# A change to a kernel

A Trainium2 kernel in Tile. Each change is traced through the code before it is run; then its result is given, and at the end why.

## The inputs

From the reference program:

~~~python
D_MODEL = 1024
BATCH = 1
SEQ = 512
DEPTH = 2
FOX_HEADS = 8
FOX_HEAD_DIM = 64
DIFF_HEADS = 4
DIFF_HEAD_DIM = 64
DIFF_V_DIM = 2 * DIFF_HEAD_DIM
FOX_WIDTH = FOX_HEADS * FOX_HEAD_DIM
DIFF_WIDTH = DIFF_HEADS * DIFF_V_DIM
MIX_WIDTH = FOX_WIDTH + DIFF_WIDTH
D_FF = 2816
Q_BLOCK = 128
ROPE_THETA = 10000.0
NORM_EPS = 1e-5
FFN_RES_WEIGHT = 0.5
IN_SPLITS = [FOX_WIDTH, FOX_WIDTH, FOX_WIDTH, FOX_HEADS,
             2 * DIFF_HEADS * DIFF_HEAD_DIM, 2 * DIFF_HEADS * DIFF_HEAD_DIM, DIFF_WIDTH]
IN_COLS = int(sum(IN_SPLITS))
IN_OFFSETS = [int(v) for v in np.cumsum(IN_SPLITS)[:-1]]
CHUNK = 64
RMS_EPS = 1e-6
M_HEADS = 4
M_HEAD_DIM = D_MODEL // 4
M_WIDTH = M_HEADS * M_HEAD_DIM
CONV_K = 4
P_GROUPS = 4
P_WINDOWS = (2, 4, 8, 16)
P_GROUP_DIM = D_MODEL // 4
P_WIDTH = P_GROUPS * P_GROUP_DIM
A_IN = 3 * M_WIDTH + 2 * M_HEADS + 2 * P_WIDTH
A_OUT_IN = M_WIDTH + P_WIDTH
C_HEADS = 8
QK_NOPE = 128
QK_ROPE = 64
QK_HEAD = QK_NOPE + QK_ROPE
V_HEAD = 128
def setup_inputs(seed=0):
    out = dict(first_inputs(seed))
    for name, value in second_inputs(seed + 1).items():
        if name != "x":
            out[name + "_2"] = value
    return out
def setup_inputs(seed=0):
    import zlib
    import numpy as np
    out = dict(_drawn_inputs(seed))
    spreads = {}
    factors = {'ffn1_norm': 3.072,
     'lambda_q2': 3.473,
     'diff_subln': 2.718,
     'ffn2_norm': 4.394,
     'a_norm_g_2': 2.756,
     'a_conv_b_2': 2.892,
     'a_head_norm_g_2': 7.653,
     'a_skip_2': 8.0,
     'c_norm_g_2': 8.0,
     'c_q_norm_g_2': 8.0,
     'c_kv_norm_g_2': 8.0,
     'c_qn_g_2': 8.0,
     'c_kn_g_2': 8.0}
    for name, (base, spread) in spreads.items():
        noise = np.random.default_rng([zlib.crc32(name.encode()), seed]).standard_normal(out[name].shape)
        drawn = base * np.exp(spread * noise) if base else spread * noise
        out[name] = __import__('jax').numpy.asarray(drawn.astype(out[name].dtype))
    for name, factor in factors.items():
        out[name] = (out[name] * factor).astype(out[name].dtype)
    return out
~~~

## The kernel

This version passes the check below. Parts that the changes do not touch are left out, as marked.

~~~python
import math
from contextlib import ExitStack
import numpy as np
import concourse.bass as bass
import concourse.tile as tile
from concourse import bass_utils, mybir
from concourse._compat import with_exitstack
F32 = mybir.dt.float32
F32R = mybir.dt.float32r
I32 = mybir.dt.int32
AF = mybir.ActivationFunctionType
ALU = mybir.AluOpType
ENG = mybir.EngineType
S = 512
D = 1024
KD = D // 128
DFF = 2816
KF = DFF // 128
KH = KF // 2
NB = S // 128
BIG = 1.0e30
TRI = [0, 512, 896, 1152]
TRI_N = 1280
WINDOWS = (2, 4, 8, 16)
TWO_PI = 2.0 * math.pi
class VecTable:
    def __init__(self):
        self.cols = {}
        self.items = []
        self.n = 0
    def add(self, name, n):
        self.cols[name] = self.n
        self.items.append(name)
        self.n += n
VT = VecTable()
# ... lines 36 to 52 left out
CONSTS = {}
_at = 0
for _n, _w in (
    ("ident", 128), ("maskT", 128), ("late", 128), ("chunk", 128), ("sel8", 8), ("sel16", 16), ("sel2", 4), ("rcnt", 4 * 16), ("cols", 8),
    ("tri", S), ("cos", S), ("sin", S), ("reset", S),
):
    CONSTS[_n] = (_at, _w)
    _at += _w
NCONST = _at
NSMALL = CONSTS["tri"][0]
def const_table():
    f = np.float32
    t = np.zeros((128, NCONST), f)
    def put(name, a, rows=128):
        o, w = CONSTS[name]
        t[:rows, o : o + w] = a
# ... lines 69 to 71 left out
    put("late", late)
    put("tri", np.concatenate([np.zeros((128, S - 128)), late], 1))
    put("chunk", np.where(p[None, :] // 64 > p[:, None] // 64, -BIG, 0.0))
    put("maskT", np.where(p[:, None] > p[None, :], -BIG, 0.0))
# ... lines 76 to 85 left out
    put("sel2", np.tile([1.0, 0.0, 0.0, 1.0], (128, 1)))
# ... lines 87 to 90 left out
    rc = np.ones((4, 16))
    for g, w in enumerate(WINDOWS):
        rc[g, : w - 1] = f(w) / np.arange(1, w)
    put("rcnt", rc.reshape(1, -1))
# ... lines 95 to 100 left out
PLAN = """
# ... lines 102 to 117 left out
PLAN_C = """
# ... lines 119 to 129 left out
class Weights:
    CH = 1024
    HF = 1024
    def __init__(self, nc, dram, raw_pool, pool):
        self.nc, self.dram, self.raw_pool, self.pool = nc, dram, raw_pool, pool
        self.blocks = []
        self.made = []
        self.at = 0
        self.loaded = 0
        self.halves = 0
        self.raw = {}
        self.hl = {}
        self.total = dram.shape[0] * self.CH
    def load_first(self):
        for c in range(2):
            t = self.raw_pool.tile([128, self.CH], F32, name=f"wr{c}", tag="wraw")
            self.raw[c] = t
            self.loaded += 1
            for s in self.pieces(c):
                self.nc.sync.dma_start(t[:, s], self.dram[c][:, s])
                yield
    def pieces(self, h):
        n = self.HF // 4 if h < 2 else self.HF
        return [slice(i, i + n) for i in range(0, self.HF, n)]
    def load_to(self, n):
        while self.loaded < min(n, self.dram.shape[0]):
            c = self.loaded
            t = self.raw_pool.tile([128, self.CH], F32, name=f"wr{c}", tag="wraw")
            self.nc.sync.dma_start(t, self.dram[c])
            self.raw[c] = t
            self.loaded += 1
    def split_to(self, n):
        per = self.CH // self.HF
        while self.halves < min(n, self.dram.shape[0] * per):
# ... lines 164 to 166 left out
            hi = self.pool.tile([128, self.HF], F32R, name=f"wh{h}", tag="whi")
            lo = self.pool.tile([128, self.HF], F32R, name=f"wl{h}", tag="wlo")
# ... lines 169 to 186 left out
        def get(k):
            o = start + k * width
            h, c = divmod(o, self.HF)
            assert c + width <= self.HF, (key, segs, c)
            hi, lo = self.hl[h]
            return hi[:, c : c + width], lo[:, c : c + width]
        return get
    def ahead(self):
        self.split_to(self.split_ahead)
@with_exitstack
def model(ctx: ExitStack, tc: tile.TileContext, a, out, weights_out, stop=None):
    nc = tc.nc
    V, A, G, PE = nc.vector, nc.scalar, nc.gpsimd, nc.tensor
    ctx.enter_context(tc.manual_schedule(engines={ENG.PE, ENG.SP}))
    cpool = ctx.enter_context(tc.tile_pool(name="cpool", bufs=1))
    gp = ctx.enter_context(tc.tile_pool(name="gp", bufs=1))
    wide = ctx.enter_context(tc.tile_pool(name="wide", bufs=1))
    rawp = ctx.enter_context(tc.tile_pool(name="rawp", bufs=3))
    wp = ctx.enter_context(tc.tile_pool(name="wp", bufs=3))
    ps_pool = ctx.enter_context(tc.tile_pool(name="psp", bufs=8, space=bass.MemoryType.PSUM))
    counter = [0]
    def nm(s):
        counter[0] += 1
        return f"{s}_{counter[0]}"
    NG = 61
    def T(s="t", w=S):
        return gp.tile([128, w], F32, name=nm(s), tag="g", bufs=NG)
    def R(s="r", w=S):
        return gp.tile([128, w], F32R, name=nm(s), tag="g", bufs=NG)
    def L(s, dt=F32):
        return gp.tile([128, TRI_N], dt, name=nm(s), tag="long", bufs=4)
    def C(s, w=8):
        return gp.tile([128, w], F32, name=nm(s), tag="col", bufs=40)
    def PS(s="ps"):
        return ps_pool.tile([128, S], F32, name=nm(s), tag="ps")
    def f(t):
        return t.bitcast(F32)
    vec = cpool.tile([128, VT.n], F32, name="vec")
    cst = cpool.tile([128, NSMALL], F32, name="cst")
    x = [cpool.tile([128, S], F32, name=f"x{k}") for k in range(KD)]
# ... lines 227 to 235 left out
    def const(name, rows=128):
        o, w = CONSTS[name]
        return cst[:rows, o : o + w]
    def col(name, k=0, rows=128):
        o = VT.cols[name] + k
        return vec[:rows, o : o + 1]
    def table(name):
        t = T(name)
        o, w = CONSTS[name]
        nc.sync.dma_start(t, a["consts"][:, o : o + w])
        return t
    ident = const("ident")
    ones = cpool.tile([128, 128], F32R, name="ones")
# ... lines 249 to 254 left out
    def act(out, in_, func, **kw):
        name = tables.get(func)
        if name is not None and name != loaded["set"]:
            by = A.preload_act_table_set(name).ins
            for i in loaded["users"]:
                order(by, i)
            loaded.update(set=name, by=by, users=[])
        ins = A.activation(out, in_, func, **kw).ins
        if name is not None:
            order(ins, loaded["by"])
            loaded["users"].append(ins)
        return ins
    def order(later, earlier):
        tc.add_manual_dep(later, earlier.name, mybir.DependencyInfo(mybir.DependencyClass.NoSync, mybir.DependencyReason.DATA), reason="table")
    start = []
    def mm3(ps, w, m, start, stop):
        PE.matmul(ps, w[0], m[0], start=start, stop=False)
        PE.matmul(ps, w[0], m[1], start=False, stop=False)
        PE.matmul(ps, w[1], m[0], start=False, stop=stop)
    def split(src, s="s", hi=None, lo=None, eng=V, heng=A):
        hi = R(s + "h") if hi is None else hi
        lo = R(s + "l") if lo is None else lo
        if heng is G:
            G.tensor_scalar(hi, src, 1.0, 1.0, ALU.mult, ALU.mult)
        else:
            act(hi, src, AF.Copy)
        eng.tensor_tensor(lo, src, f(hi), op=ALU.subtract)
        return hi, lo
    def colsums(ps, *srcs):
        for t in range(NB):
            for i, o in enumerate(srcs):
                PE.matmul(ps[:, t : t + 1], o[:, t * 128 : (t + 1) * 128], one_at(o), start=i == 0, stop=i == len(srcs) - 1)
        return ps[:, :NB]
    def one_at(o):
        b = o.base_partition()
        return f(ones[b : b + o.shape[0], 0:1])
    def rsqrt_cols(v):
        n = v.shape[-1]
        r, t = C("r", n), C("t", n)
        act(t, v, AF.Ln, scale=-2.0)
        act(r, t, AF.Exp, scale=-0.5)
        V.tensor_tensor(t, r, r, op=ALU.mult)
        V.tensor_tensor(t, t, v, op=ALU.mult)
        V.scalar_tensor_tensor(r, t, 1.5, r, op0=ALU.add, op1=ALU.mult)
        return r
    def half_mean(ps, n, eps):
        v = C("v", NB)
        V.tensor_scalar(v, ps, -0.5 / n, -0.5 * eps, ALU.mult, ALU.add)
        return v
    def spread(c):
        ps = PS("sp")
        for t in range(NB):
            PE.transpose(ps[:, t * 128 : (t + 1) * 128], c[:, t : t + 1].to_broadcast([128, 128]), ident)
        return ps
    class Norm:
        def __init__(self, gain, n, eps):
            self.gain, self.n, self.eps = gain, n, eps
            self.hl = []
            self.acc = None
        def add(self, src, k, square=True):
            hi, lo = R("nh"), R("nl")
            one = act(hi, src, AF.Copy, scale=self.gain(k))
            two = V.scalar_tensor_tensor(lo, src, self.gain(k), f(hi), op0=ALU.mult, op1=ALU.subtract).ins
            self.hl.append((hi, lo))
            if square:
                self.square(src, k)
            return one, two
        def square(self, src, k):
            sq = T("sq")
            act(sq, src, AF.Square)
            if self.acc is None:
                self.acc = sq
            else:
                eng = V if k == KD - 1 else G
                eng.tensor_tensor(self.acc, self.acc, sq, op=ALU.add)
        def squares(self):
            sq = [T("sq") for _ in range(KD)]
            for k in range(KD):
                act(sq[k], x[k], AF.Square)
                if k > 1:
                    (V if k % 2 else G).tensor_tensor(sq[k % 2], sq[k % 2], sq[k], op=ALU.add)
            V.tensor_tensor(sq[0], sq[0], sq[1], op=ALU.add)
            self.acc = sq[0]
        def sums(self):
            self.v = half_mean(colsums(PS("cs"), self.acc), self.n, self.eps)
            self.cols = rsqrt_cols(self.v)
        def finish(self):
            self.rstd = T("rstd")
            act(self.rstd, spread(self.cols), AF.Copy)
            return self.rstd
        def rc(self, t):
            return self.cols[:, t : t + 1]
    def mtile(blk, hl, ps=None, ks=None, first=True, last=True, nk=None):
        ps = PS("mt") if ps is None else ps
        ks = list(range(len(hl))) if ks is None else ks
        for i, k in enumerate(ks):
            mm3(ps, blk(k), hl[k], start=first and i == 0, stop=last and i == len(ks) - 1)
        return ps
    def pair_first(b0, b1, hl):
        p0, p1 = PS("pf"), PS("pf")
        n = len(hl)
        mtile(b0, hl, p0, range(n - 1), last=False)
        mtile(b1, hl, p1, range(n - 1), last=False)
        mtile(b0, hl, p0, [n - 1], first=False)
        mtile(b1, hl, p1, [n - 1], first=False)
        return p0, p1
    def pair_of_one(b, hl):
        ps = PS("pf"), PS("pf")
        for k, m in enumerate(hl):
            w = b(k)
            for i, p in enumerate(ps):
                mm3(p, [t[:, i * 128 : (i + 1) * 128] for t in w], m, start=k == 0, stop=k == len(hl) - 1)
        return ps
    def ffn(nrm, kgu, kdn, l, nxt):
        rst = [None]
        def weights(j):
            return ws.take((kgu, l), 0, KD, [(j * 128, 128)]), ws.take((kgu, l), 0, KD, [(DFF + j * 128, 128)])
        def hidden(pg, pu):
            z, u = T("z"), T("u")
            V.tensor_tensor(z, pg, rst[0], op=ALU.mult)
            act(z, z, AF.Silu)
            V.tensor_tensor(u, pu, rst[0], op=ALU.mult)
            V.tensor_tensor(u, z, u, op=ALU.mult)
            return split(u, "hid")
        def first_two():
            p0 = pair_of_one(ws.take((kgu, l), 0, KD, [(0, 128), (DFF, 128)]), nrm.hl)
            if nrm.acc is None:
                nrm.squares()
            b1 = weights(1)
            pg = mtile(b1[0], nrm.hl)
            nrm.sums()
            pu = mtile(b1[1], nrm.hl)
            rst[0] = nrm.finish()
            h = [hidden(*p0), hidden(pg, pu)]
            ws.ahead()
            return h
        def gate_up(j):
            b = weights(j)
            r = hidden(mtile(b[0], nrm.hl), mtile(b[1], nrm.hl))
            ws.ahead()
            return r
        def down(m, half, hid):
            b = ws.take((kdn, l), half * KH * 128, KH, [(m * 128, 128)])
            ps = mtile(b, hid)
            V.scalar_tensor_tensor(x[m], ps, 0.5, x[m], op0=ALU.mult, op1=ALU.add)
            if half == 1:
                nxt.add(x[m], m)
            ws.ahead()
        h0 = first_two()
        if l == 0 and kgu == "ffn1_w_gate_up":
            small_constants()
        h0 += [gate_up(j) for j in range(2, KH)]
        h1 = [gate_up(KH)]
        for m in range(KD):
            down(m, 0, h0)
        h1 += [gate_up(KH + j) for j in range(1, KH)]
        for m in range(KD):
            down(m, 1, h1)
    def vecgain(name):
        return lambda k: col(name, k)
    def finish_early():
        for k in range(KD):
            nc.sync.dma_start(out[:, k, :], x[k])
    def log_sigmoid(t, rows):
        e, w, d, r = T("lse"), T("lsw"), T("lsd"), T("lsr")
        e, w, d, r = e[:rows], w[:rows], d[:rows], r[:rows]
        V.scalar_tensor_tensor(e, t, -1.0, t, op0=ALU.mult, op1=ALU.max)
        act(e, e, AF.Exp, scale=-1.0)
        V.tensor_scalar(w, e, 1.0, None, ALU.add)
        V.scalar_tensor_tensor(d, w, -1.0, e, op0=ALU.add, op1=ALU.subtract)
        V.reciprocal(r, w)
        V.tensor_tensor(d, d, r, op=ALU.mult)
        act(w, w, AF.Ln)
        V.tensor_tensor(w, w, d, op=ALU.subtract)
        V.scalar_tensor_tensor(t, t, 0.0, w, op0=ALU.min, op1=ALU.subtract)
        return t
    def rotate(ps, cos, sin):
        t1, t2 = T("t1"), T("t2")
        for j in range(4):
            act(t2[32 * j : 32 * j + 32], ps[32 * (j ^ 1) : 32 * (j ^ 1) + 32], AF.Copy)
        V.tensor_tensor(t1, ps, cos, op=ALU.mult)
        G.tensor_tensor(t2, t2, sin, op=ALU.mult)
        V.tensor_tensor(t1, t1, t2, op=ALU.add)
        return t1
    NAT = [0, 128, 384, 768]
    GROUPS = [[0], [1], [2, 3]]
    class Attention:
        def __init__(self, comps, scale, v, dv, bias=None, mask=None, mask_r=None, lam=None):
            self.comps, self.scale, self.v, self.dv = comps, scale, v, dv
            self.bias, self.mask, self.mask_r, self.lam = bias, mask, mask_r, lam
            self.kscale = None
            self.P = []
            self.rs = []
        def scores(self, c):
            qk = self.comps[c]
            banks = {3: (PS("sc"), 0)}
            banks[2] = (PS("sc"), 0)
            p = PS("sc")
            banks[1], banks[0] = (p, 128), (p, 0)
            P = L("P")
            self.P.append(P)
            m, rs = C("m"), C("rs")
            self.rs.append(rs)
            for qb in range(NB):
                ps, o = banks[qb]
                n = (qb + 1) * 128
                for i, (q, k) in enumerate(qk):
                    PE.matmul(ps[:, o : o + n], q[:, qb * 128 : n], k[:, :n], start=i == 0, stop=i == len(qk) - 1 and self.mask_r is None)
                if self.mask_r is not None:
                    PE.matmul(ps[:, o + n - 128 : o + n], ident_r, self.mask_r, start=False, stop=True)
            for qb in range(NB):
                ps, o = banks[qb]
                n = (qb + 1) * 128
                s = ps[:, o : o + n]
                dst = P[:, NAT[qb] : NAT[qb] + n]
                mc, rc = m[:, qb : qb + 1], rs[:, qb : qb + 1]
                if self.kscale is None:
                    bias = self.bias[:, :n] if self.bias is not None else self.mask[:, S - n :]
                    V.tensor_tensor_reduce(dst, s, bias, -self.scale, 3.0e38, ALU.add, ALU.min, mc)
                    act(dst, dst, AF.Exp, bias=mc, scale=-1.0, accum_out=rc)
                else:
                    V.tensor_tensor_reduce(dst, s, self.kscale[:, :n], self.qscale(qb), -3.0e38, ALU.mult, ALU.max, mc)
                    V.tensor_scalar(mc, mc, -1.0, None, ALU.mult)
                    act(dst, dst, AF.Exp, bias=mc, accum_out=rc)
                V.reciprocal(rc, rc)
                if len(self.comps) == 1:
                    G.tensor_scalar(dst, dst, rc, 1.0, ALU.mult, ALU.mult)
                elif c == 1:
                    p0 = self.P[0][:, NAT[qb] : NAT[qb] + n]
                    G.tensor_scalar(dst, dst, rc, self.lam, ALU.mult, ALU.mult)
                    V.scalar_tensor_tensor(p0, p0, self.rs[0][:, qb : qb + 1], dst, op0=ALU.mult, op1=ALU.subtract)
        def transposes(self):
            P = self.P[0]
            self.PT = L("PTh", F32R), L("PTl", F32R)
            for grp in GROUPS:
                ps = PS("tr")
                o = 0
                for kb in grp:
                    for qb in range(kb, NB):
                        PE.transpose(ps[:, o : o + 128], P[:, NAT[qb] + kb * 128 : NAT[qb] + kb * 128 + 128], ident)
                        o += 128
                sl = slice(TRI[grp[0]], TRI[grp[0]] + o)
                split(ps[:, :o], hi=self.PT[0][:, sl], lo=self.PT[1][:, sl])
        def step(self, s):
            {"S": lambda: self.scores(0), "s": lambda: self.scores(1), "T": self.transposes, "P": self.pv, "Q": self.done2, "N": self.done3}[s]()
        def done2(self):
            pass
        def done3(self):
            pass
        def pv(self):
            ps = PS("pv")
            for kb in range(NB):
                sl = slice(TRI[kb], TRI[kb] + S - kb * 128)
                mm3(ps[: self.dv, kb * 128 :], self.v(kb), [t[:, sl] for t in self.PT], kb == 0, kb == NB - 1)
            self.o = ps
            self.done(ps)
    def thirds(q, k):
        return [(q[0], k[0]), (q[0], k[1]), (q[1], k[0])]
    def run_heads(heads, fills):
        prev = late = None
        for h, head in enumerate(heads):
            for c in range(len(head.comps)):
                head.scores(c)
                if c == 0:
                    if late is not None:
                        late.done2()
                    if prev is not None:
                        prev.transposes()
                for fn in fills[h][c]:
                    fn()
            if late is not None:
                late.done3()
            if prev is not None:
                prev.pv()
            for fn in fills[h][-1]:
                fn()
            late, prev = prev, head
        return late, prev
    lam_t = T("lam")
    nc.sync.dma_start(lam_t, a["lam"].rearrange("p a b -> p (a b)"))
    lam_s = cpool.tile([128, 4], F32, name="lam_s")
    lam_c = [cpool.tile([128, 1], F32, name=f"lam{l}") for l in range(2)]
    def lambdas():
        scr = T("lams")
        for i in range(4):
            V.tensor_tensor_reduce(scr[:, :64], lam_t[:, 128 * i : 128 * i + 64], lam_t[:, 128 * i + 64 : 128 * i + 128], 1.0, 0.0, ALU.mult, ALU.add, lam_s[:, i : i + 1])
        act(lam_s, lam_s, AF.Exp)
        for l in range(2):
            init = 0.8 - 0.6 * math.exp(-0.3 * l)
            V.scalar_tensor_tensor(lam_c[l], lam_s[:, 2 * l : 2 * l + 1], init, lam_s[:, 2 * l + 1 : 2 * l + 2], op0=ALU.add, op1=ALU.subtract)
    sel8 = cpool.tile([128, 8], F32R, name="sel8")
    ident_r = cpool.tile([128, 128], F32R, name="ident_r")
    sel16 = cpool.tile([128, 16], F32R, name="sel16")
    sel2 = cpool.tile([128, 4], F32R, name="sel2")
    chunk_r = cpool.tile([128, 128], F32R, name="chunk_r")
    late_r = cpool.tile([128, 128], F32R, name="late_r")
    def small_constants():
        for t, src in ((sel8, const("sel8")), (ident_r, ident), (sel16, const("sel16")), (sel2, const("sel2")), (chunk_r, const("chunk")), (late_r, const("late"))):
            one = act(t, src, AF.Copy)
            if start:
                order(one, start[0])
    def stacked_weights(src, n, at, name):
        w = T(name, KD * n).rearrange("p (k n) -> p k n", n=n)
        nc.sync.dma_start(w, src)
        m = at + n
        s = wide.tile([128, KD * m], F32R, name=nm(name), tag="stacked")
        G.memset(f(s), 0.0)
        s = s.rearrange("p (k n) -> p k n", n=m)
        split(w, hi=s[:, :, :n], lo=s[:, :, at:])
        return s
    def stacked(ps, w, n, at, hl, ks):
        for k in ks:
            hi, lo = hl[k]
            both = lambda: PE.matmul(ps[: at + n], w[:, k, :], hi, start=k == 0, stop=k == KD - 1)
            if k == 0:
                both()
            PE.matmul(ps[:n], w[:, k, :n], lo, start=False, stop=False)
            if k > 0:
                both()
    def residual(x_m, ps):
        V.tensor_tensor(x_m, ps, x_m, op=ALU.add)
    def mixer(nrm, l, nxt):
        key = ("w_in", l)
        lam_init = 0.8 - 0.6 * math.exp(-0.3 * l)
        fq, fk, dq, dk = [None] * 4, [None] * 4, [None] * 4, [None] * 4
        fv, dv = {}, {}
        o = [None] * KD
        st = {}
        gw = stacked_weights(a["ffw"][l], 8, 32, "ffw")
        st["tri"], cos, sin = table("tri"), table("cos"), table("sin")
        def blk(c0):
            return ws.take(key, 0, KD, [(c0, 128)])
        def halves(r):
            return slice(64 * r, 64 * r + 64), slice(64 - 64 * r, 128 - 64 * r)
        def operands(dst, i, z):
            if dst is fq or dst is dq:
                dst[i] = R("q"), R("q")
                for r in range(2):
                    own, other = halves(r)
                    split(z[own], hi=dst[i][r][own], lo=dst[i][r][other], eng=G, heng=A)
            else:
                dst[i] = R("k"), R("k"), R("kl")
                for r in range(2):
                    own, other = halves(r)
                    split(z[own], hi=dst[i][r][own], lo=dst[i][2][own], eng=G, heng=A)
                for r in range(2):
                    own, other = halves(r)
                    act(dst[i][r][other], z[own], AF.Copy)
        def pair(q, k, r):
            own, _ = halves(r)
            return [(q[r], k[r]), (q[r][own], k[2][own])]
        def plain(dst, i, ps):
            z = T("z")
            V.tensor_tensor(z, ps, st["rst"], op=ALU.mult)
            operands(dst, i, z)
        def rope(dst, i, ps):
            t = rotate(ps, st["cos"], st["sin"])
            return lambda: operands(dst, i, t)
        def project(dst, i, c0, evict):
            hold = {}
            def part(j):
                def go():
                    if j == 0:
                        hold["b"], hold["p"] = blk(c0), PS("mt")
                    mtile(hold["b"], nrm.hl, hold["p"], ks=(2 * j, 2 * j + 1), first=j == 0, last=j == 3)
                    if j == 3:
                        hold["later"] = evict(dst, i, hold["p"])
                        ws.ahead()
                return go
            return [part(j) for j in range(4)] + [lambda: hold["later"] and hold["later"]()]
        def stack(dst, t, i, ps):
            dst[t, i] = R("vs")
            s = dst[t, i].rearrange("p (h c d) -> p h c d", c=2, d=64)
            src = ps.rearrange("p (h d) -> p h d", d=64)
            act(s[:, :, 0], src, AF.Copy, scale=st["rc"](t))
            V.scalar_tensor_tensor(s[:, :, 1], src, st["rc"](t), f(s[:, :, 0]), op0=ALU.mult, op1=ALU.subtract)
        def apart(dst, t, i, ps):
            dst[t, i] = R("vs")
            hi, lo = dst[t, i][:, :256], dst[t, i][:, 256:]
            act(hi, ps, AF.Copy, scale=st["rc"](t))
            V.scalar_tensor_tensor(lo, ps, st["rc"](t), f(hi), op0=ALU.mult, op1=ALU.subtract)
        def values(dst, i, c0, evict):
            hold = {}
            def part(t):
                def go():
                    if t == 0:
                        hold["b"] = ws.take(key, 0, KD, [(c0 + 256 * i, 256)])
                    ps = PS("v")[:, :256]
                    for k in range(KD):
                        mm3(ps, [y[:, t * 128 : (t + 1) * 128] for y in nrm.hl[k]], hold["b"](k), k == 0, k == KD - 1)
                    evict(dst, t, i, ps)
                    if t % 2:
                        ws.ahead()
                return go
            return [part(t) for t in range(NB)]
        def gates(ps):
            t = T("ff")[:8]
            act(t, ps[32:40], AF.Copy)
            V.tensor_tensor(t, ps[:8], t, op=ALU.add)
            V.tensor_tensor(t, t, st["rst"][:8], op=ALU.mult)
            V.tensor_scalar(t, t, col(("forget_bias", l), 0, 8), None, ALU.add)
            log_sigmoid(t, 8)
            cum = T("cum")[:8]
            V.tensor_tensor_scan(cum, t, t, 0.0, ALU.add, ALU.bypass)
            cr = R("cr")
            G.memset(f(cr)[:40], 0.0)
            split(cum, hi=cr[0:8], lo=cr[32:40])
            st["cr"] = cr
        def fox_bias(h):
            ps = PS("cb")
            PE.matmul(ps, sel8[:40, h : h + 1].to_broadcast([40, 128]), st["cr"][:40], start=True, stop=True)
            nb = T("nb")
            act(nb, ps, AF.Copy)
            return nb
        class Fox(Attention):
            def __init__(self, h):
                self.h = h
                super().__init__([None], 0.125, None, 64, mask_r=late_r)
            def scores(self, c):
                i, r = divmod(self.h, 2)
                self.comps = [pair(fq[i], fk[i], r)]
                self.bias = fox_bias(self.h)
                super().scores(c)
            def pv(self):
                ps = PS("pv")
                n, c = divmod(self.h, 4)
                for kb in range(NB):
                    sl = slice(TRI[kb], TRI[kb] + S - kb * 128)
                    v, d = fv[kb, n][:, 128 * c : 128 * c + 128], ps[:, kb * 128 :]
                    both = lambda: PE.matmul(d, v, self.PT[0][:, sl], start=kb == 0, stop=kb == NB - 1)
                    if kb == 0:
                        both()
                    PE.matmul(d[:64], v[:, :64], self.PT[1][:, sl], start=False, stop=False)
                    if kb > 0:
                        both()
                i, r = divmod(self.h, 2)
                rows = slice(64 * r, 64 * r + 64)
                if r == 0:
                    o[i] = R("oh"), R("ol")
                t = T("fo")
                act(t[rows], ps[64:], AF.Copy)
                V.tensor_tensor(t[rows], ps[:64], t[rows], op=ALU.add)
                split(t[rows], hi=o[i][0][rows], lo=o[i][1][rows], eng=G)
        class Diff(Attention):
            def __init__(self, h):
                self.h = h
                super().__init__([None, None], 0.125, None, 128, mask=st["tri"], lam=lam_c[l])
            def scores(self, c):
                self.comps[c] = pair(dq[self.h], dk[self.h], c)
                n, r = divmod(self.h, 2)
                self.v = lambda kb: [dv[kb, n][:, at : at + 128] for at in (128 * r, 256 + 128 * r)]
                super().scores(c)
            def done(self, ps):
                self.y = T("dy")
                act(self.y, ps, AF.Copy)
                self.sq = T("dsq")
                act(self.sq, ps, AF.Square)
            def done2(self):
                self.r = rsqrt_cols(half_mean(colsums(PS("cs"), self.sq), 128, 1e-5))
            def done3(self):
                V.scalar_tensor_tensor(self.y, self.y, st["subln"], spread(self.r), op0=ALU.mult, op1=ALU.mult)
                o[4 + self.h] = split(self.y, "od")
        p0, p1 = pair_first(blk(0), blk(512), nrm.hl)
        pg = PS("ff")
        stacked(pg, gw, 8, 32, nrm.hl, range(4))
        nrm.sums()
        stacked(pg, gw, 8, 32, nrm.hl, range(4, KD))
        st["rst"] = nrm.finish()
        st["rc"] = nrm.rc
        gates(pg)
        plain(fq, 0, p0)
        plain(fk, 0, p1)
        if l == 0:
            lambdas()
        st["subln"] = C("subln", 1)
        V.tensor_scalar(st["subln"], col(("diff_subln", l)), 1.0 - lam_init, None, ALU.mult)
        st["cos"], st["sin"] = T("cosr"), T("sinr")
        V.tensor_tensor(st["cos"], cos, st["rst"], op=ALU.mult)
        V.tensor_tensor(st["sin"], sin, st["rst"], op=ALU.mult)
        def wout_a(m):
            def go():
                b = ws.take(("w_out", l), 0, 4, [(m * 128, 128)])
                residual(x[m], mtile(b, o[:4], ks=range(4)))
                ws.ahead()
            return go
        work, heads = {}, {}
        for i in range(2):
            work[f"fv{i}"] = values(fv, i, 1024, stack)
            work[f"dv{i}"] = values(dv, i, 2568, apart)
        for i in range(4):
            work[f"fq{i}"] = project(fq, i, 128 * i, plain)
            work[f"fk{i}"] = project(fk, i, 512 + 128 * i, plain)
            work[f"dq{i}"] = project(dq, i, 1544 + 128 * i, rope)
            work[f"dk{i}"] = project(dk, i, 2056 + 128 * i, rope)
            heads[f"D{i}"] = Diff(i)
        for h in range(8):
            heads[f"F{h}"] = Fox(h)
        for m in range(KD):
            work[f"w{m}"] = [wout_a(m)]
        for token in PLAN.split():
            name, _, i = token.partition(".")
            if name in heads:
                heads[name].step(i)
            else:
                work[name][int(i or 0)]()
        last = heads["D3"]
        blks = {}
        def part_b(m, ks, ps=None):
            if m not in blks:
                blks[m] = ws.take(("w_out", l), 512, 4, [(m * 128, 128)])
            b = blks[m]
            return mtile(lambda k: b(k - 4), o, ps, ks=ks, first=4 in ks, last=7 in ks)
        pss = [part_b(0, [4, 5, 6])]
        last.done2()
        pss += [part_b(m, [4, 5, 6]) for m in (1, 2)]
        last.done3()
        pss += [part_b(m, [4, 5, 6]) for m in (3, 4)]
        for m in range(KD):
            if m < 5:
                part_b(m, [7], pss[m])
            else:
                pss.append(part_b(m, [4, 5, 6, 7]))
            residual(x[m], pss[m])
            nxt.add(x[m], m)
            ws.ahead()
    class ChainedNorm(Norm):
        def __init__(self, g1, g2):
            super().__init__(g2, D, 1e-6)
            self.g1 = g1
            self.acc1 = None
        def add(self, src, k):
            sq = T("sq")
            act(sq, src, AF.Square)
            if self.acc1 is None:
                self.acc1 = sq
            else:
                G.tensor_tensor(self.acc1, self.acc1, sq, op=ALU.add)
            V.tensor_scalar(src, src, self.g1(k), None, ALU.mult)
            super().add(src, k)
        def sums(self):
            self.cols1 = rsqrt_cols(half_mean(colsums(PS("cs"), self.acc1), D, 1e-5))
            t = C("t", NB)
            V.tensor_tensor(t, self.cols1, self.cols1, op=ALU.mult)
            V.tensor_tensor(t, colsums(PS("cs"), self.acc), t, op=ALU.mult)
            self.cols = rsqrt_cols(half_mean(t, D, 1e-6))
            V.tensor_tensor(self.cols, self.cols, self.cols1, op=ALU.mult)
        def finish(self):
            r1 = T("rstd1")
            act(r1, spread(self.cols1), AF.Copy)
            for k in range(KD):
                G.tensor_tensor(x[k], x[k], r1, op=ALU.mult)
            return super().finish()
    def angles():
        cols = const("cols")
        pi = gp.tile([128, S], I32, name=nm("pos"), tag="g", bufs=NG)
        nc.sync.dma_start(pi, a["pos"][0].partition_broadcast(128))
        ang, k, kh = T("ang"), T("kk"), T("kh")
        V.tensor_copy(ang, pi)
        V.tensor_scalar(ang, ang, cols[:, 0:1], None, ALU.mult)
        magic = 12582912.0
        V.tensor_scalar(k, ang, 1.0 / TWO_PI, cols[:, 1:2], ALU.mult, ALU.add)
        V.tensor_scalar(k, k, magic, None, ALU.add)
        V.tensor_scalar(k, k, magic, None, ALU.subtract)
        V.tensor_scalar(kh, k, 1.0 / 4096.0, magic, ALU.mult, ALU.add)
        V.tensor_scalar(kh, kh, magic, 4096.0, ALU.subtract, ALU.mult)
        V.tensor_tensor(k, k, kh, op=ALU.subtract)
        c1 = math.floor(TWO_PI * 512) / 512
        c2 = math.floor((TWO_PI - c1) * 2.0**21) / 2.0**21
        c3 = TWO_PI - c1 - c2
        for c in (c1, c2, c3):
            for t in (kh, k):
                V.scalar_tensor_tensor(ang, t, -c, ang, op0=ALU.mult, op1=ALU.add)
        V.tensor_scalar(ang, ang, cols[:, 2:3], None, ALU.add)
        lim = float(np.nextafter(np.float32(math.pi), np.float32(0)))
        V.tensor_scalar(ang, ang, lim, -lim, ALU.min, ALU.max)
        act(ang, ang, AF.Sin)
        cos, sin = T("cosp"), T("sinp")
        for j in range(4):
            d, sn, cs = slice(32 * j, 32 * j + 32), slice(64 * (j // 2), 64 * (j // 2) + 32), slice(64 * (j // 2) + 32, 64 * (j // 2) + 64)
            act(cos[d], ang[cs], AF.Copy)
            act(sin[d], ang[sn], AF.Copy, scale=1.0 if j % 2 else -1.0)
        return cos, sin
    def layer_a(nrm, nxt):
        key = ("a_w_in_2", 0)
        st = {}
        yb, ya = [None] * KD, [None] * KD
        reset = table("reset")
        maskT_r = R("maskTr", 128)
        act(maskT_r, const("maskT"), AF.Copy)
        gw = stacked_weights(a["agw"], 48, 64, "agw")
        def blk(c0):
            return ws.take(key, 0, KD, [(c0, 128)])
        def scaled(ps, s):
            z = T(s)
            V.tensor_tensor(z, ps, st["rst"], op=ALU.mult)
            return z
        def pool_mix(i, ps):
            g = i // 2
            w = WINDOWS[g]
            xs = scaled(ps, "xp")
            s = xs
            for sh in (1, 2, 4, 8)[: g + 1]:
                t = T("pw")
                G.tensor_tensor(t[:, sh:], s[:, sh:], s[:, : S - sh], op=ALU.add)
                G.tensor_copy(t[:, :sh], s[:, :sh])
                s = t
            G.tensor_tensor(s[:, : w - 1], s[:, : w - 1], const("rcnt")[:, g * 16 : g * 16 + w - 1], op=ALU.mult)
# ... lines 862 to 864 left out
        def pool_out(g, mix, zs):
            for m in range(2):
                b = ws.take(("a_pool_w_2", (0, g)), 0, 2, [(m * 128, 128)])
                ps = mtile(b, mix[2 * g : 2 * g + 2])
                i = 2 * g + m
                V.scalar_tensor_tensor(zs[i], ps, col("a_pool_scale_2", i), zs[i], op0=ALU.mult, op1=ALU.mult)
                yb[i] = split(zs[i], "yb")
        def silu(ps, fn=AF.Silu):
            z = scaled(ps, "zs")
            act(z, z, fn)
            return z
# ... lines 876 to 882 left out
        p5 = mtile(blk(3080 + 5 * 128), nrm.hl)
        st["rst"] = nrm.finish()
        for i, p in ((6, p6), (7, p7), (4, p4), (5, p5)):
            mix[i] = pool_mix(i, p)
# ... lines 887 to 896 left out
        V.tensor_tensor(ig, ps[32:48], ig, op=ALU.add)
        V.tensor_tensor(lf, lf, st["rst"][:16], op=ALU.mult)
        V.tensor_scalar(lf, lf, col("b_f", 0, 16), None, ALU.add)
        V.tensor_tensor(ig, ig, st["rst"][:16], op=ALU.mult)
        V.tensor_scalar(ig, ig, col("b_i", 0, 16), None, ALU.add)
        log_sigmoid(lf, 16)
# ... lines 903 to 923 left out
        def head_x(h):
# ... lines 925 to 927 left out
            for i in (2 * h, 2 * h + 1):
                z = scaled(mtile(blk(i * 128), nrm.hl), "xm")
                hd.xm.append(split(z, "xm"))
                y = T("xc")
                act(y, z, AF.Identity, bias=col("a_conv_b_2", i), scale=col(("a_conv_w_2", 3), i))
                for j in range(1, 4):
                    V.scalar_tensor_tensor(y[:, j:], z[:, : S - j], col(("a_conv_w_2", 3 - j), i), y[:, j:], op0=ALU.mult, op1=ALU.add)
# ... lines 935 to 939 left out
        def head_qkv(hd):
            hd.q, hd.k, hd.v = [], [], []
            for dst, name in ((hd.q, "a_w_q_2"), (hd.k, "a_w_k_2")):
                for m in range(2):
                    b = ws.take((name, (0, hd.h)), 0, 2, [(m * 128, 128)])
                    dst.append(split(mtile(b, hd.xch), "qk"))
                ws.ahead()
            b = ws.take(("a_w_v_2", (0, hd.h)), 0, 2, [(0, 256)])
# ... lines 948 to 954 left out
        def head_scores(hd):
            h = hd.h
            W = L("W")
            hd.P = L("Ph", F32R), L("Pl", F32R)
            for sb in range(NB):
                n = S - sb * 128
                pb = PS("xb")
                r = h * 4 + sb
                PE.matmul(pb[:, :n], sel16[:48, r : r + 1].to_broadcast([48, 128]), xr[:48, sb * 128 :], start=True, stop=False)
                PE.matmul(pb[:, :128], ident_r, maskT_r, start=False, stop=True)
                w = W[:, TRI[sb] : TRI[sb] + n]
                act(w, pb[:, :n], AF.Exp, bias=bcol[:, 16 * sb + r : 16 * sb + r + 1])
                ps = PS("sT")
                for k in range(2):
# ... lines 969 to 972 left out
        def head_num(hd):
            num = [PS("num") for _ in range(2)]
            den, pe = PS("den"), PS("em")
            PE.matmul(pe, sel16[:48, 4 * hd.h : 4 * hd.h + 1].to_broadcast([48, 128]), em[:48], start=True, stop=True)
            emb = T("emb")
            act(emb, pe, AF.Copy)
# ... lines 979 to 1003 left out
        def head_om(hd):
            hd.om = []
            for i in (2 * hd.h, 2 * hd.h + 1):
                hd.om.append(silu(mtile(blk(1024 + i * 128), nrm.hl), AF.Sigmoid))
                ws.ahead()
        def head_zm(hd):
            hd.zm = []
            for i in (2 * hd.h, 2 * hd.h + 1):
                hd.zm.append(silu(mtile(blk(2056 + i * 128), nrm.hl)))
                ws.ahead()
        def head_norm(hd):
            hd.r = rsqrt_cols(half_mean(colsums(PS("cs"), hd.sq), 256, 1e-6))
        def head_out(hd):
            r = spread(hd.r)
            for m in range(2):
                i = 2 * hd.h + m
                y = hd.y[m]
                V.scalar_tensor_tensor(y, y, col("a_head_norm_g_2", i), r, op0=ALU.mult, op1=ALU.mult)
                V.scalar_tensor_tensor(y, hd.xc[m], col("a_skip_2", i), y, op0=ALU.mult, op1=ALU.add)
                G.tensor_tensor(y, y, hd.zm[m], op=ALU.mult)
                ya[i] = split(y, "ya")
        def wout(m, r0, ops):
            b = ws.take(("a_w_out_2", 0), r0 * 128, len(ops), [(m * 128, 128)])
            residual(x[m], mtile(b, ops))
            ws.ahead()
# ... lines 1029 to 1036 left out
        for h in range(4):
# ... lines 1038 to 1044 left out
            if h < 3:
                nh = head_x(h + 1)
            else:
                head_zm(hd)
            head_num(hd)
# ... lines 1050 to 1066 left out
    def layer_c(nrm, cos, sin):
        key = ("c_w_in_2", 0)
        H = 8
        q, k, qr, qsq, ksq_, rows_, rqk, kb_, z, o = ([None] * H for _ in range(10))
        rsq, v = [None] * 4, [None] * 4
        def blk(segs, nk=KD, name=key, r0=0):
            return ws.take(name, r0, nk, segs)
        def cblk(c0):
            return blk([(c0, 128)])
        def zproj(h):
            hold = {}
            def first():
                hold["b"], hold["p"] = cblk(704 + 128 * h), PS("z")
                mtile(hold["b"], nrm.hl, hold["p"], ks=range(4), last=False)
            def second():
                mtile(hold["b"], nrm.hl, hold["p"], ks=range(4, KD), first=False)
                z[h] = T("z")
                V.tensor_tensor(z[h], hold["p"], nrm.rstd, op=ALU.mult)
                act(z[h], z[h], AF.Silu)
                ws.ahead()
            return [first, second]
# ... lines 1088 to 1100 left out
        SQ = 192.0**0.5
# ... lines 1102 to 1156 left out
        def gained(ps, g, s):
            hi, lo = R(s + "h"), R(s + "l")
            act(hi, ps, AF.Copy, scale=g)
            V.scalar_tensor_tensor(lo, ps, g, f(hi), op0=ALU.mult, op1=ALU.subtract)
            sq = T("sq")
            act(sq, ps, AF.Square)
            return hi, lo, sq
        def key_(h):
            k[h] = gained(mtile(blk([(h * 256, 128)], 2, ("c_w_ukv_2", 0)), nkv.hl), col("kn_nope"), "k")
            ksq_[h] = split(k[h][2], "ksq", eng=G, heng=G)
        def nope(h):
            q[h] = gained(mtile(blk([(h * 192, 128)], 3, ("c_w_uq_2", 0)), nq.hl), qgain, "q")
            rows = slice(64 * (h % 2), 64 * (h % 2) + 64)
            G.tensor_tensor(q[h][2][rows], q[h][2][rows], rsq[h // 2][rows], op=ALU.add)
            qsq[h] = split(q[h][2], "qsq", eng=G, heng=G)
            ws.ahead()
        def rot(p):
            segs = [((2 * p + r) * 192 + 128, 64) for r in range(2)]
            ps = mtile(blk(segs, 3, ("c_w_uq_2", 0)), nq.hl)
            rsq[p] = T("rsq")
            act(rsq[p], ps, AF.Square)
            t = rotate(ps, cos, sin)
            for r in range(2):
                a_, b_ = slice(64 * r, 64 * r + 64), slice(64 - 64 * r, 128 - 64 * r)
                qr[2 * p + r] = R("qr")
                split(t[a_], hi=qr[2 * p + r][a_], lo=qr[2 * p + r][b_])
        def sums(h):
            ps = PS("qk")
            for i, (s_, j) in enumerate(((s_, j) for j, sq in ((0, qsq[h]), (1, ksq_[h])) for s_ in sq)):
                PE.matmul(ps[:2], sel2[:, 2 * j : 2 * j + 2], s_, start=i == 0, stop=i == 3)
            rows_[h] = T("qkr")
            act(rows_[h][:2], ps[:2], AF.Copy)
        def stats(h):
            ps = PS("qkc")
            for t in range(NB):
                PE.transpose(ps[:, 2 * t : 2 * t + 2], rows_[h][:2, t * 128 : (t + 1) * 128], ident[:2, :2])
            v_ = C("v", 2 * NB)
            V.scalar_tensor_tensor(v_, ps[:, : 2 * NB], -0.5, B, op0=ALU.mult, op1=ALU.add)
            rqk[h] = rsqrt_cols(v_)
        def key_scale(h):
            kb_[h] = T("kb")
            act(kb_[h], spread(rqk[h][:, 1 : 2 * NB : 2]), AF.Copy)
        class Mla(Attention):
            def __init__(self, h):
                self.h = h
                super().__init__([None], None, None, 128, mask_r=chunk_r)
            def scores(self, c):
                h = self.h
                p, r = divmod(h, 2)
                rows = slice(64 * r, 64 * r + 64)
                self.comps[0] = thirds(q[h], k[h]) + [(qr[h], kr[0]), (qr[h][rows], kr[1][rows])]
                self.kscale = kb_[h]
                self.qscale = lambda qb: rqk[h][:, 2 * qb : 2 * qb + 1]
                self.v = lambda kb: [t[:, (kb % 2) * 256 + r * 128 : (kb % 2) * 256 + r * 128 + 128] for t in v[p][kb // 2]]
                super().scores(c)
            def done(self, ps):
                t = z[self.h]
                V.tensor_tensor(t, ps, t, op=ALU.mult)
                o[self.h] = split(t, "o", eng=G)
        blks = {}
        def wout(m, ks, ps=None, last=True):
            g = ks[0] // 4
            if (m, g) not in blks:
                blks[m, g] = ws.take(("c_w_out_2", 0), g * 512, 4, [(m * 128, 128)])
            b = blks[m, g]
            ps = mtile(lambda i: b(i - 4 * g), o, ps, ks=ks, first=ks[0] % 4 == 0, last=last)
            if last:
                residual(x[m], ps)
                ws.ahead()
            return ps
        pss = {}
        def part_b(m):
            pss[m] = wout(m, [4, 5, 6], last=False)
# ... lines 1230 to 1236 left out
        for token in PLAN_C.split():
            name, _, i = token.partition(".")
            if name in heads:
                heads[name].step(i)
            else:
                steps[name][int(i or 0)]()
        for m in range(KD):
            wout(m, [7] if m in pss else range(4, KD), pss.get(m))
            nc.sync.dma_start(out[:, m, :], x[m])
    nxt = Norm(vecgain(("mix_norm" if stop == "mix" else "ffn1_norm", 0)), D, 1e-5)
    if stop not in ("a", "c"):
        made = [nxt.add(x[k], k, square=stop == "mix") for k in range(KD)]
# ... lines 1249 to 1258 left out
        for l in range(2):
            n1 = Norm(vecgain(("mix_norm", l)), D, 1e-5)
            if stop != "mix":
                ffn(nxt, "ffn1_w_gate_up", "ffn1_w_down", l, n1)
            else:
                n1 = nxt
            if stop == "ffn1":
# ... lines 1266 to 1270 left out
            if l == 0:
                nxt = Norm(vecgain(("ffn1_norm", 1)), D, 1e-5)
            else:
                nxt = ChainedNorm(vecgain("final_norm"), vecgain("a_norm_g_2"))
            ffn(n2, "ffn2_w_gate_up", "ffn2_w_down", l, nxt)
    else:
        small_constants()
        nxt = ChainedNorm(vecgain("final_norm"), vecgain("a_norm_g_2"))
# ... lines 1279 to 1282 left out
    if stop != "c":
        cos, sin = layer_a(nxt, nc_)
        if stop == "a":
            return finish_early()
    else:
        for k in range(KD):
            nc_.add(x[k], k)
        cos, sin = angles()
    layer_c(nc_, cos, sin)
def _weights_array(blocks, inputs, n_chunks):
    w = np.zeros((n_chunks * Weights.CH // 128, 128, 128), np.float32)
    at = 0
    for key, r0, nk, segs in blocks:
# ... lines 1296 to 1299 left out
        src = inputs[name]
        for i in (l if isinstance(l, tuple) else (l,)):
            src = src[i]
        blk = np.concatenate([src[r0 : r0 + nk * 128, c : c + n] for c, n in segs], 1)
# ... lines 1304 to 1308 left out
    per = Weights.CH // 128
    return np.ascontiguousarray(w.reshape(n_chunks, per, 128, 128).transpose(0, 2, 1, 3).reshape(n_chunks, 128, Weights.CH))
def _vecs(inputs):
    t = np.zeros((128, VT.n), np.float32)
    def put(name, v):
        v = np.asarray(v, np.float32)
        n = v.size // 128
        if n == 0:
            t[: v.size, VT.cols[name]] = v
        else:
            t[:, VT.cols[name] : VT.cols[name] + n] = v.reshape(n, 128).T
    for l in range(2):
# ... lines 1321 to 1337 left out
N_CHUNKS = 423
# ... lines 1339 to 1353 left out
def kernel(_stop=None, _prog=None, **inputs):
# ... lines 1355 to 1359 left out
    a = {n: nc.dram_tensor(n, v.shape, mybir.dt.from_np(v.dtype), kind="ExternalInput").ap() for n, v in arrays.items()}
    a["W"] = nc.dram_tensor("W", (N_CHUNKS, 128, Weights.CH), F32, kind="ExternalInput").ap()
    out = nc.dram_tensor("out_0_dram", (128, KD, S), F32, kind="ExternalOutput").ap()
# ... lines 1363 to 1372 left out
~~~

## The check

Each version is built for the chip and then run in the instruction-level simulator with its race detector on. The run must end, and the outputs must be finite and agree with the reference within bounds. A version can fail by a data race, a semaphore race, a deadlock, NaN or inf, wrong values, a read of memory that it has not written, or a refusal by the build. The simulator fills memory that was never written with NaN and refuses most reads of bytes that still belong to an earlier tile. Tile gives a tile its slot at its first write; tiles of one tag take their slots in the order in which the code first writes them, while other ready work may be reordered; a deadlock over slots is found when the kernel is built.

## Change 1, to the kernel above

~~~diff
--- before.py
+++ after.py
@@ -458,7 +458,7 @@
             for qb in range(NB):
                 ps, o = banks[qb]
                 n = (qb + 1) * 128
-                for i, (q, k) in enumerate(qk):
+                for i, (q, k) in enumerate(qk if qb else qk[::-1]):
                     PE.matmul(ps[:, o : o + n], q[:, qb * 128 : n], k[:, :n], start=i == 0, stop=i == len(qk) - 1 and self.mask_r is None)
                 if self.mask_r is not None:
                     PE.matmul(ps[:, o + n - 128 : o + n], ident_r, self.mask_r, start=False, stop=True)
@@ -669,11 +669,10 @@
         class Fox(Attention):
             def __init__(self, h):
                 self.h = h
-                super().__init__([None], 0.125, None, 64, mask_r=late_r)
+                super().__init__([None], 0.125, None, 64, mask=st["tri"])
             def scores(self, c):
                 i, r = divmod(self.h, 2)
-                self.comps = [pair(fq[i], fk[i], r)]
-                self.bias = fox_bias(self.h)
+                self.comps = [[(sel8[:40, self.h : self.h + 1].to_broadcast([40, S]), st["cr"][:40])] + pair(fq[i], fk[i], r)]
                 super().scores(c)
             def pv(self):
                 ps = PS("pv")
~~~

### Trace

1. The diff, hunk by hunk.
- Hunk 1, `Attention.scores`: for qb = 0 the list `qk` is walked in reverse; touches the order of matmuls into the "sc" PSUM tiles and which one carries `start`. Used by Fox, Diff and Mla.
- Hunk 2, `Fox.__init__`: `mask_r=late_r` becomes `mask=st["tri"]`; the mask matmul goes, `stop` moves to the last pair.
- Hunk 2, `Fox.scores`: `fox_bias` goes (one "ps" tile, one "g" tile `nb`, one Copy); a pair of `sel8[:40]` broadcast to [40, S] and `st["cr"][:40]` is put first in `comps`.

2. Names and first writes. `st["tri"]` is set by `table("tri")` at the top of `mixer`, before `Fox(h)` is built. `sel8` is written in `small_constants()`, called in the first `ffn`. `st["cr"]` rows 0 to 39 are written in `gates(pg)` by the memset and `split(cum, hi=cr[0:8], lo=cr[32:40])`, before the PLAN loop. `self.bias` stays None, so `self.mask[:, S - n :]` is taken, with its last 128 columns `late`. Every read has a writer ahead of it.

3. Operands of the new matmul. Stationary: `q[:, qb * 128 : n]` of the broadcast, [40, 128], F32R in SBUF. Moving: `cr[:40, :n]`, F32R, both from partition 0; n is at most 512, one bank. The output has 128 partitions. The removed `fox_bias` matmul had these two operands with the same shapes. The new part is the slice of a step-0 dimension, which stays on the same element.

4. Banks. qb 3 and qb 2 have a tile each; qb 0 takes columns 0:128 and qb 1 columns 128:384 of `p`. Does the `start` of qb 1 damage qb 0? The Trainium skill, "PSUM — Partial Sum Buffer", states that a first matmul clears bits over the bank, not data; "TensorE: Matmul & The Clock Gate" states that matmuls start and end in program order. All qb 0 matmuls precede qb 1's `start`, so its sums are final.

5. Row tiles. That PSUM statement comes with a warning: two TensorE writes from different row tiles into one bank collide unless synchronised. `pair` gives `(q[r], k[r])` on 128 rows (call it full) and `(q[r][own], k[2][own])` on 64 rows (half): rows 0:64 for r = 0, rows 64:128 for r = 1. The new matmul (sel) uses rows 0:40. Can a sel matmul sit next to a half on rows 64:128 in one bank?
- Head F1, qb 0, reversed, bank `p`: half(64:128, start), full, sel(stop).
- qb 1, bank `p`: sel(start), full, half(64:128).
- qb 2, own bank: sel, full, half. qb 3, own bank: sel, full, half.
Without the reversal qb 0 would end on half(64:128) and qb 1 open on sel in the same bank. With it the boundary is sel, sel, one row tile. Inside each group a full-row matmul stands between them. At qb 1 to 2 and 2 to 3, half(64:128) is followed by sel, but in another live tile, so another bank. For r = 0 both lie on the low rows.

6. Hunk 1 on the other heads. Diff: qb 0 is half(start), full(stop); qb 1 is full, half. Mla: five pairs reversed, the half-row one first, then the `chunk_r` mask matmul. Each writes 128 partitions and the same columns, so `start=i == 0` still resets the whole region. The sum only changes order.

7. Values. Before: `V.tensor_tensor_reduce(dst, s, bias, -self.scale, ...)` had s = qk + late and bias = sel8·cr broadcast over partitions, columns :n. After: s = sel8·cr[:, :n] + qk and bias = tri. The same three terms are added, then scaled by -0.125. Any factor in `sel8` enters unchanged; its table lines are left out. The term enters an fp32 accumulation instead of a VectorE add, a rounding difference only. Masked entries are near 1e30 in size and finite, as Diff's use of `tri` with this instruction requires.

8. Slots and waits. Each Fox head drops one "ps" and one "g" allocation. `tri` now has Fox readers too; if a Fox scores step comes after the last Diff one, one of 61 "g" slots is held longer. PLAN is left out, so that order cannot be traced. The dropped `nb` offsets the slot around each Fox head. Tile derives waits from accesses, so the dependencies on `cr` and `sel8` pass to the new matmuls.

9. Forecast. No certain fault was found. The riskiest access is the 40-row matmul beside a rows-64:128 matmul in bank `p`, closed by `qk if qb else qk[::-1]`. A slot deadlock from the longer life of `tri` remains a small possibility. The version should pass.

Verdict before the run: it passes the check (chance of passing: 80 in 100).

### Result

The version failed with a data race.

~~~text
PsumBankConflict: PSUM bank conflict (core 0): PE WRITE(sc_273_3125) and the earlier PE WRITE(sc_273_3125) both use PSUM bank 1, partitions 0-31, and nothing orders them: the earlier instruction is PE instruction #1941 and engine PE is only synchronized with PE instructions through #1856. PSUM collision: two Tensor Engine matmuls from different row tiles (stationary operands at SBUF partitions 64 and 0, tiling mode 64x128) write the same PSUM bank quadrant (partitions 0-127 and 0-127) without ordering. The PE array runs different row tiles of one tiling mode concurrently; on trn2 this is NRT error 1004 (PSUM_COLLISION) at 4 or more fp32 columns per matmul and silently wrong sums at 1-2 columns.
Prior Instruction I-3129 :  PE Matmult wait:S[Pool_49]>=17 out=[dt.float32@sc_273_3125_set:[[512, 128], [1, 128]]] in=[dt.float32r@kl_231_2694_set+32768:[[512, 64], [1, 128]], dt.float32r@q_227_2685_set+32768:[[512, 64], [1, 128]]] start_tensor_calc=True stop_tensor_calc=False tile_size=(64, 128) tile_position=(64, 0) 
Current Instruction I-3131 :  PE Matmult out=[dt.float32@sc_273_3125_set:[[512, 128], [1, 128]]] in=[dt.float32r@cr_224_2678_set:[[512, 40], [1, 128]], dt.float32r@sel8_114_set+1:[[8, 40], [0, 128]]] start_tensor_calc=False stop_tensor_calc=True tile_size=(64, 128) tile_position=(0, 0) 
~~~

## Trying a fix

Two matmuls into `sc_273`, bank 1, are unordered. I-3129 (PE #1941) is the half of `pair` for r = 1: 64 rows at tile position (64, 0), with start. I-3131 multiplies `sel8` by `cr`: 40 rows, hence tile (64, 128) at (0, 0), with stop. That is qb 0 reversed: half, full, sel. PE is synchronized only through #1856, so the full-row matmul between them does not satisfy the check. qb 1, 2 and 3 repeat the pairing as sel, full, half. The pair added in `Fox.scores` with `sel8[:40]` set this off; reversal cannot separate it. A repair must keep the term off the low row tile. Widening both operands to 128 rows serves every head and qb; it needs `cr` rows 40:128 zero, so `gates` must clear the whole tile.

~~~diff
--- before.py
+++ after.py
@@ -658,5 +658,5 @@
             V.tensor_tensor_scan(cum, t, t, 0.0, ALU.add, ALU.bypass)
             cr = R("cr")
-            G.memset(f(cr)[:40], 0.0)
+            G.memset(f(cr), 0.0)
             split(cum, hi=cr[0:8], lo=cr[32:40])
             st["cr"] = cr
@@ -673,5 +673,5 @@
             def scores(self, c):
                 i, r = divmod(self.h, 2)
-                self.comps = [[(sel8[:40, self.h : self.h + 1].to_broadcast([40, S]), st["cr"][:40])] + pair(fq[i], fk[i], r)]
+                self.comps = [[(sel8[:, self.h : self.h + 1].to_broadcast([128, S]), st["cr"])] + pair(fq[i], fk[i], r)]
                 super().scores(c)
             def pv(self):
~~~

Each Fox bank then holds full-row matmuls and halves of a single row tile, the mix that Diff already uses. Rows 40:128 of `cr` are zero and `small_constants` writes all of `sel8`, likely from finite table values, so the added products are zero. No tile is added, and the failing version had already been built and run, which makes a slot deadlock unlikely. The remaining risk is a later fault hidden by this one, or a bound on the values. Chance of passing: 90 in 100.

The patched version passed the check.

The run confirms that widening cures the fault, though it was not run on a chip. The patch keeps the change. "A repair must keep the term off the low row tile" is too strong: even heads have their halves on that tile, and a separate bank or a wait would also do. Finite `sel8` rows 40:128 were a guess at left-out table lines; neither the reversal nor the wider memset was tested alone.

## Why change 1 failed

The deciding rule is in the message and in the Trainium skill, "PSUM — Partial Sum Buffer": different row tiles of one tiling mode must not write one bank quadrant unsynchronised.

In the original kernel, all 64-row matmuls of one `scores` call shared one set of rows, and the 40-row matmul had its own `PS("cb")`.

For overlapping writes the skill reports error 1004 from 4 fp32 columns; each write here has at least 128.

The trace in hindsight. Step 5 listed the exact sequence, "half(64:128, start), full, sel(stop)", and dismissed it with "Inside each group a full-row matmul stands between them." It assumed that only neighbouring matmuls collide, while the rule it cited asks for synchronisation. The printed `scores` loop holds no wait between matmuls into `ps`.

Step 9 named the right pair of matmuls as the riskiest access, but its "closed by" is false. The reversal stays in the patched version and is not its cure: with the 40-row pair, either order puts both row tiles into the same bank, in every qb group of an odd head. The unreversed order would likely fail alike (not run).

Step 3's "the same shapes" left out that `fox_bias` moved all 512 columns into a tile of its own, and that separate tile was the protection.

The slot deadlock of steps 8 and 9 did not arise: the patched version keeps `mask=st["tri"]` and passes.

To carry over. When a matmul on 64 or fewer rows joins a PSUM accumulation group, list the tile size and start partition of every matmul writing that bank, not only its neighbours. Two row tiles of one tiling mode (rows and columns, as in the message's 64x128) at different start partitions that write one bank quadrant need, for example, a wait or an explicit drain between them, separate banks or quadrants, or one of them widened to all rows with zeros; reordering or a full-row matmul in between does not satisfy the check.
